# Rework of the layer boundary: output store moved to the sync queue, residual adds and x transposes reordered, final y reduction moved into the last eviction

A Trainium2 kernel in raw Bass, reviewed for correctness before it was run.

## The reference

~~~python
import math
import jax, jax.numpy as jnp
from jax import lax
import numpy as np
D_MODEL = 2048
BATCH = 1
SEQ = 256
DEPTH = 2
HEAD_DIM = 128
ATTN_HEADS = 12
ATTN_WIDTH = ATTN_HEADS * HEAD_DIM
DILATION_PATTERNS = ((128, 1), (512, 4), (2048, 16))
ATTN_BLOCK = 128
CONV_WIDTH = 1536
CONV_KERNEL = 3
RET_HEADS = 12
RET_HEAD_DIM = 128
RET_WIDTH = RET_HEADS * RET_HEAD_DIM
RET_CHUNK = 128
ROPE_BASE = 10000.0
NORM_EPS = 1e-6
IN_WIDTHS = (ATTN_WIDTH, ATTN_WIDTH, ATTN_WIDTH, ATTN_WIDTH,
             CONV_WIDTH, CONV_WIDTH, CONV_WIDTH, CONV_WIDTH,
             RET_WIDTH, RET_WIDTH, RET_WIDTH, RET_WIDTH,
             D_MODEL, D_MODEL, D_MODEL)
N_IN = sum(IN_WIDTHS)
kernel_name = "hybrid_dilated_conv_retention_gated_merge"
def rms_norm(x, g):
    xf = x.astype(jnp.float32)
    y = xf * lax.rsqrt(jnp.mean(xf * xf, axis=-1, keepdims=True) + NORM_EPS)
    return (y * g.astype(jnp.float32)).astype(x.dtype)
def dilated_pattern_attn(q, k, v, window, dil):
    B, S, H, E = q.shape
    n = S // dil
    w = window // dil
    blk = math.gcd(n, ATTN_BLOCK)
    nblk = n // blk
    qs = q.reshape(B, nblk, blk, dil, H, E)
    pad = ((0, 0), (w, 0), (0, 0), (0, 0), (0, 0))
    kp = jnp.pad(k.reshape(B, n, dil, H, E), pad)
    vp = jnp.pad(v.reshape(B, n, dil, H, E), pad)
    kidx = (jnp.arange(nblk) * blk)[:, None] + jnp.arange(blk + w)[None, :]
    kb = kp[:, kidx]
    vb = vp[:, kidx]
    qpos = (jnp.arange(nblk) * blk)[:, None] + jnp.arange(blk)[None, :]
    kpos = kidx - w
    dist = qpos[:, :, None] - kpos[:, None, :]
    mask = (kpos[:, None, :] >= 0) & (dist >= 0) & (dist <= w)
    s = jnp.einsum('bnqrhe,bnkrhe->bnrhqk', qs, kb) * (E ** -0.5)
    s = jnp.where(mask[None, :, None, None], s, -jnp.inf)
    m = jnp.max(s, axis=-1)
    p = jnp.exp(s - m[..., None])
    l = jnp.sum(p, axis=-1)
    o = jnp.einsum('bnrhqk,bnkrhe->bnqrhe', p, vb)
    m_t = m.transpose(0, 1, 4, 2, 3)
    l_t = l.transpose(0, 1, 4, 2, 3)
    o = (o / l_t[..., None]).reshape(B, S, H, E)
    lse = (m_t + jnp.log(l_t)).reshape(B, S, H)
    return o, lse
def dilated_mixture_attn(q, k, v):
    q = q.astype(jnp.float32); k = k.astype(jnp.float32); v = v.astype(jnp.float32)
    outs, lses = [], []
    for window, dil in DILATION_PATTERNS:
        o, lse = dilated_pattern_attn(q, k, v, window, dil)
        outs.append(o); lses.append(lse)
    alpha = jax.nn.softmax(jnp.stack(lses, 0), axis=0)
    return jnp.einsum('gbsh,gbshe->bshe', alpha, jnp.stack(outs, 0))
def causal_short_conv(u, w, b):
    K = w.shape[0]
    S = u.shape[1]
    up = jnp.pad(u, ((0, 0), (K - 1, 0), (0, 0)))
    y = b + w[K - 1] * u
    for j in range(K - 1):
        y = y + w[j] * up[:, j:j + S]
    return y
def rotary(x, pos):
    half = x.shape[-1] // 2
    inv_freq = ROPE_BASE ** (-jnp.arange(half, dtype=jnp.float32) / half)
    ang = pos[:, None] * inv_freq[None, :]
    cos = jnp.cos(ang)[None, :, None, :]
    sin = jnp.sin(ang)[None, :, None, :]
    x1, x2 = x[..., :half], x[..., half:]
    return jnp.concatenate([x1 * cos - x2 * sin, x1 * sin + x2 * cos], axis=-1)
def retention(q, k, v):
    B, S, H, E = q.shape
    C = RET_CHUNK
    nc = S // C
    pos = jnp.arange(S, dtype=jnp.float32)
    q = rotary(q.astype(jnp.float32), pos)
    k = rotary(k.astype(jnp.float32), pos) * (E ** -0.5)
    v = v.astype(jnp.float32)
    log_gamma = jnp.log1p(-jnp.exp2(-5.0 - jnp.arange(H, dtype=jnp.float32)))
    idx = jnp.arange(C, dtype=jnp.float32)
    rel = idx[:, None] - idx[None, :]
    decay_mask = jnp.where(rel[None] >= 0,
                           jnp.exp(jnp.maximum(rel, 0.0)[None] * log_gamma[:, None, None]), 0.0)
    q_decay = jnp.exp((idx + 1.0)[None, :] * log_gamma[:, None])[None, :, :, None]
    k_decay = jnp.exp((C - 1.0 - idx)[None, :] * log_gamma[:, None])[None, :, :, None]
    chunk_decay = jnp.exp(C * log_gamma)[None, :, None, None]
    def chunks(t):
        return t.reshape(B, nc, C, H, E).transpose(1, 0, 3, 2, 4)
    def step(state, inp):
        qi, ki, vi = inp
        inner = jnp.einsum('bhqe,bhke->bhqk', qi, ki) * decay_mask[None]
        o = jnp.einsum('bhqk,bhke->bhqe', inner, vi) \
            + jnp.einsum('bhqe,bhef->bhqf', qi, state) * q_decay
        state = state * chunk_decay + jnp.einsum('bhke,bhkf->bhef', ki * k_decay, vi)
        return state, o
    state0 = jnp.zeros((B, H, E, E), jnp.float32)
    _, o = lax.scan(step, state0, (chunks(q), chunks(k), chunks(v)))
    o = o.transpose(1, 0, 3, 2, 4).reshape(B, S, H, E)
    return o * lax.rsqrt(jnp.mean(o * o, axis=-1, keepdims=True) + NORM_EPS)
def hybrid_layer(x, pre_g, post_g, w_in, conv_w, conv_b, w_branch_a, w_branch_c, w_branch_r, w_out):
    B, S, _ = x.shape
    h = rms_norm(x, pre_g)
    proj = h @ w_in
    cuts, acc = [], 0
    for wdt in IN_WIDTHS[:-1]:
        acc += wdt
        cuts.append(acc)
    (q_a, k_a, v_a, z_a, u_c, b_c, c_c, z_c,
     q_r, k_r, v_r, z_r, g_a, g_c, g_r) = jnp.split(proj, cuts, axis=-1)
    ah = lambda t: t.reshape(B, S, ATTN_HEADS, HEAD_DIM)
    o_a = dilated_mixture_attn(ah(q_a), ah(k_a), ah(v_a)).reshape(B, S, ATTN_WIDTH).astype(x.dtype)
    o_a = o_a * jax.nn.silu(z_a)
    o_c = b_c * causal_short_conv(c_c * u_c, conv_w, conv_b) * jax.nn.silu(z_c)
    rh = lambda t: t.reshape(B, S, RET_HEADS, RET_HEAD_DIM)
    o_r = retention(rh(q_r), rh(k_r), rh(v_r)).reshape(B, S, RET_WIDTH).astype(x.dtype)
    o_r = o_r * jax.nn.silu(z_r)
    merged = (jax.nn.sigmoid(g_a) * (o_a @ w_branch_a)
              + jax.nn.sigmoid(g_c) * (o_c @ w_branch_c)
              + jax.nn.sigmoid(g_r) * (o_r @ w_branch_r))
    y = merged @ w_out
    return x + rms_norm(y, post_g)
def setup_inputs(seed: int = 0) -> dict:
    key = jax.random.key(seed)
    ks = jax.random.split(key, 11)
    f32 = jnp.float32
    x = jax.random.normal(ks[0], (BATCH, SEQ, D_MODEL), f32)
    pre_norm_g = 1.0 + 0.1 * jax.random.normal(ks[1], (DEPTH, D_MODEL), f32)
    post_norm_g = 1.0 + 0.1 * jax.random.normal(ks[2], (DEPTH, D_MODEL), f32)
    w_in = jax.random.normal(ks[3], (DEPTH, D_MODEL, N_IN), f32) * (D_MODEL ** -0.5)
    conv_w = jax.random.normal(ks[4], (DEPTH, CONV_KERNEL, CONV_WIDTH), f32) * (CONV_KERNEL ** -0.5)
    conv_b = 0.02 * jax.random.normal(ks[5], (DEPTH, CONV_WIDTH), f32)
    w_branch_a = jax.random.normal(ks[6], (DEPTH, ATTN_WIDTH, D_MODEL), f32) * (ATTN_WIDTH ** -0.5)
    w_branch_c = jax.random.normal(ks[7], (DEPTH, CONV_WIDTH, D_MODEL), f32) * (CONV_WIDTH ** -0.5)
    w_branch_r = jax.random.normal(ks[8], (DEPTH, RET_WIDTH, D_MODEL), f32) * (RET_WIDTH ** -0.5)
    w_out = jax.random.normal(ks[9], (DEPTH, D_MODEL, D_MODEL), f32) * (D_MODEL ** -0.5)
    return {"x": x, "pre_norm_g": pre_norm_g, "post_norm_g": post_norm_g, "w_in": w_in,
            "conv_w": conv_w, "conv_b": conv_b, "w_branch_a": w_branch_a,
            "w_branch_c": w_branch_c, "w_branch_r": w_branch_r, "w_out": w_out}
def reference(x, pre_norm_g, post_norm_g, w_in, conv_w, conv_b, w_branch_a, w_branch_c, w_branch_r, w_out):
    for layer in range(DEPTH):
        x = hybrid_layer(x, pre_norm_g[layer], post_norm_g[layer], w_in[layer],
                         conv_w[layer], conv_b[layer], w_branch_a[layer],
                         w_branch_c[layer], w_branch_r[layer], w_out[layer])
    return x
_drawn_inputs = setup_inputs
def setup_inputs(seed=0):
    import zlib
    import numpy as np
    out = dict(_drawn_inputs(seed))
    spreads = {}
    factors = {'conv_b': 3.398}
    for name, (base, spread) in spreads.items():
        noise = np.random.default_rng([zlib.crc32(name.encode()), seed]).standard_normal(out[name].shape)
        drawn = base * np.exp(spread * noise) if base else spread * noise
        out[name] = __import__('jax').numpy.asarray(drawn.astype(out[name].dtype))
    for name, factor in factors.items():
        out[name] = (out[name] * factor).astype(out[name].dtype)
    return out
~~~

## The kernel before

This version passed the check below.

Parts that the change does not touch are left out, as marked.

~~~python
import math
from contextlib import ExitStack
import numpy as np
import concourse.bass as bass
from concourse import mybir
F32 = mybir.dt.float32
F32R = mybir.dt.float32r
ALU = mybir.AluOpType
ACT = mybir.ActivationFunctionType
AX_X = mybir.AxisListType.X
P = 128
DEPTH = 2
D_MODEL = 2048
SEQ = 256
TILES = SEQ // P
WIDTH = 1536
HEADS = WIDTH // P
DILATIONS = ((128, 1), (512, 4), (2048, 16))
ROPE_BASE = 10000.0
EPS = 1e-6
COLS = 512
HPB = COLS // P
GROUPS = WIDTH // COLS
OUT_BLOCKS = D_MODEL // COLS
KT = D_MODEL // P
KT_MIX = WIDTH // P
CHUNK = 4
HALF = 2
RAW_SLOTS = 4
SPLIT_SLOTS = 4
SIDE_BANKS = 4
MIXERS = ("attention", "conv", "retention")
SECTION = {"attention": {"q": 0, "k": 1, "v": 2, "z": 3},
           "conv": {"u": 4, "b": 5, "c": 6, "z": 7},
           "retention": {"q": 8, "k": 9, "v": 10, "z": 11}}
ROLES = {"attention": "vqkz", "conv": "ucbz", "retention": "vqkz"}
GATES_AT = 12 * GROUPS
STEPS = {"attention": TILES + TILES + HPB + HPB + HPB // 2 + TILES,
         "conv": TILES + TILES,
         "retention": TILES + TILES + HPB + HPB // 2 + TILES}
X_STEPS = TILES * KT // HPB
MERGE_STEPS = TILES * OUT_BLOCKS
CONST_PARTS = (("ident", P), ("log_count", 3 * P), ("causal", 3 * P), ("cos", TILES * 64),
               ("sin", TILES * 64), ("neg_sin", TILES * 64), ("gamma_q", TILES * HEADS),
               ("gamma_v", TILES * HEADS))
CONST_AT, CONST_COLS = {}, 0
# ... lines 47 to 49 left out
PARAM_COLS = KT + 4 * KT_MIX
# ... lines 51 to 64 left out
BLOCKS = layer_blocks()
NBLOCKS = len(BLOCKS)
FIRST_HALF = [0]
for _b in BLOCKS:
    FIRST_HALF.append(FIRST_HALF[-1] + _b[2] // HALF)
HALVES = FIRST_HALF[-1]
CHUNKS = HALVES * HALF // CHUNK
BLOCK_OF = [n for n, _b in enumerate(BLOCKS) for _ in range(_b[2] // HALF)]
PER_BLOCK_GROUP = len(ROLES["attention"])
MIXER_BLOCKS = PER_BLOCK_GROUP * GROUPS + 2 * OUT_BLOCKS
AHEAD = SPLIT_SLOTS
def split_before(j):
    return [0] if j == 0 else [2 * j - 1, 2 * j]
X_HALVES = 2 * OUT_BLOCKS - 1
def first_block(mixer, g):
    return MIXER_BLOCKS * MIXERS.index(mixer) + PER_BLOCK_GROUP * g
def step0(mixer, g):
    before = X_STEPS
    for m in MIXERS[:MIXERS.index(mixer)]:
        before += GROUPS * STEPS[m]
    return before + g * STEPS[mixer]
MERGE_STEP0 = step0("retention", GROUPS)
SIDE_STEPS = MERGE_STEP0 + MERGE_STEPS
assert NBLOCKS % 2 == 0 and SIDE_STEPS % SIDE_BANKS == 0
assert HALVES % SPLIT_SLOTS == 0 and CHUNKS % RAW_SLOTS == 0
B = KT // HALF
def due(table, offset=0):
# ... lines 92 to 97 left out
PE_DUE = due({
# ... lines 99 to 103 left out
ACT_DUE = due({
# ... lines 105 to 108 left out
DVE_DUE = due({
# ... lines 110 to 114 left out
EVICT_DUE = {FIRST_HALF[n + 1] - 1 + AHEAD: n for n in range(NBLOCKS)}
SQUARES_FROM = B
EVICT_DUE[SQUARES_FROM + OUT_BLOCKS + 2] = EVICT_DUE.pop(FIRST_HALF[1] - 1 + AHEAD)
MERGE_BLOCK0 = first_block("retention", GROUPS) + OUT_BLOCKS
MERGE_DUE = {FIRST_HALF[MERGE_BLOCK0 + j + 1] + 2: j for j in range(OUT_BLOCKS)}
MERGE_DRAIN_DUE = {h + AHEAD: j for h, j in MERGE_DUE.items()}
RESIDUAL_DUE = FIRST_HALF[MERGE_BLOCK0 + OUT_BLOCKS] + AHEAD + 1
def build(nc, x, w_in, w_attention, w_conv, w_retention, w_out, post_g, params, consts, out):
# ... lines 123 to 129 left out
    x_rows = x.rearrange("(t p) d -> p t d", p=P)
    out_rows = out.rearrange("(t p) d -> p t d", p=P)
    with ExitStack() as ctx:
        def sb(name, shape, dt=F32):
            return ctx.enter_context(nc.sbuf_tensor(name, shape, dt))
        def sem(name):
            return ctx.enter_context(nc.semaphore(name))
# ... lines 137 to 143 left out
        merged = sb("merged", [P, TILES, D_MODEL])
        gates = sb("gates", [P, TILES, D_MODEL])
        post_gain = sb("post_gain", [P, D_MODEL])
        v_sb = sb("v_sb", [P, TILES, COLS])
# ... lines 148 to 154 left out
        probsT = sb("probsT", [P, HPB, 3 * P])
        par_all = sb("par_all", [P, DEPTH * PARAM_COLS])
        par = sb("par", [P, PARAM_COLS])
        cst = sb("cst", [P, CONST_COLS])
        stat = sb("stat", [P, 72])
        exponent = sb("exponent", [P, 8])
        ps = [ctx.enter_context(nc.psum_tensor(f"ps{i}", [P, COLS], F32)) for i in range(8)]
# ... lines 162 to 171 left out
        x_ssq, x_sum, x_rstd = stat[:, 56:64], stat[:, 0:2], stat[:, 2:4]
        y_ssq, y_sum, y_rstd = stat[:, 4:12], stat[:, 12:14], stat[:, 14:16]
        neg_max, row_sum, row_inv = stat[:, 16:24], stat[:, 24:32], stat[:, 32:40]
        o_ssq, o_rstd = stat[:, 40:48], stat[:, 48:56]
# ... lines 176 to 187 left out
        tables_in = sem("tables_in")
        residual_in = [sem(f"residual_in{j}") for j in range(OUT_BLOCKS)]
        zeroed = sem("zeroed")
        par_ready = sem("par_ready")
        post_gain_in = sem("post_gain_in")
        x_new = sem("x_new")
        x_squared = sem("x_squared")
        x_sum_ready = sem("x_sum_ready")
# ... lines 196 to 199 left out
        rotated = sem("rotated")
        maxes = sem("maxes")
        neg_max_ready = sem("neg_max_ready")
        exp_ready = sem("exp_ready")
        inv_ready = sem("inv_ready")
        conv_steps = sem("conv_steps")
        conv_gated = sem("conv_gated")
        conv_trail = sem("conv_trail")
        o_squared = sem("o_squared")
        o_ssq_ready = sem("o_ssq_ready")
        o_mean = sem("o_mean")
        o_rstd_ready = sem("o_rstd_ready")
        ret_gated = sem("ret_gated")
        out_lead = sem("out_lead")
        merged_ready = sem("merged_ready")
        y_squared = sem("y_squared")
        y_sum_ready = sem("y_sum_ready")
        y_mean = sem("y_mean")
        y_rstd_ready = sem("y_rstd_ready")
        residual_out = sem("residual_out")
        sp_passed = sem("sp_passed")
        pool_passed = sem("pool_passed")
        def chunk_landed(l, i):
            return raw_in[i % RAW_SLOTS], l * (16 * CHUNKS // RAW_SLOTS) + 16 * (i // RAW_SLOTS + 1)
        def done_half(l, h):
            return half_done, l * HALVES + (SPLIT_SLOTS + h + 1)
        def done_block(l, n):
            return done_half(l, FIRST_HALF[n + 1] - 1)
        def moved_out(l, n):
            return evicted[n % 2], l * (TILES * NBLOCKS // 2) + TILES * (n // 2 + 2)
        def bank_free(l, n):
            return evicted[n % 2], l * (TILES * NBLOCKS // 2) + TILES * (n // 2 + 1)
        def step_ready(l, m):
            return side_ready, l * SIDE_STEPS + (m + 1)
        def step_drained(l, m):
            return drained[m % SIDE_BANKS], l * (SIDE_STEPS // SIDE_BANKS) + (m // SIDE_BANKS + 2)
        def side_bank_free(l, m):
            return drained[m % SIDE_BANKS], l * (SIDE_STEPS // SIDE_BANKS) + (m // SIDE_BANKS + 1)
        def count(semaphore, per_layer):
            return lambda l, n: (semaphore, l * per_layer + n)
        group_no = {(m, g): GROUPS * i + g for i, m in enumerate(MIXERS) for g in range(GROUPS)}
# ... lines 241 to 252 left out
        def tok(t):
            return slice(t * P, (t + 1) * P)
        def head(h):
            return slice(h * P, (h + 1) * P)
        def heads4(ap):
            return ap.rearrange("p (h c) -> p h c", h=HPB)
        block = ctx.enter_context(nc.Block())
        @block.sync
        def _(sp):
            sp.dma_start(ident, consts[:, 0:P]).then_inc(ident_in, 16)
            sp.dma_start(par_all[:, :], params).then_inc(params_in, 16)
            sp.dma_start(gates[:, :, 0:COLS], x_rows[:, :, 0:COLS]).then_inc(residual_in[0], 16)
            with sp.Fori(0, DEPTH) as l:
                for n, (name, col, tiles, _what) in enumerate(BLOCKS):
                    for c in range(tiles // CHUNK):
                        i = FIRST_HALF[n] * HALF // CHUNK + c
                        sp.wait_ge(trail_ready, l * HALVES + (2 * i + 2))
                        sp.sem_inc(sp_passed, 1)
                        sp.dma_start(
                            raw[:, i % RAW_SLOTS, :].rearrange("p (k n) -> p k n", k=CHUNK),
                            weights[name][:, bass.ds(l * tiles + c * CHUNK, CHUNK), col:col + COLS],
                        ).then_inc(raw_in[i % RAW_SLOTS], 16)
        @block.gpsimd
        def _(pool):
            def wait(semaphore, value):
                pool.wait_ge(semaphore, value)
                pool.sem_inc(pool_passed, 1)
            def rstd(src, mean_sem, mean_value, dst, width, n):
                pool.tensor_scalar(dst, src, 1.0 / width, EPS, ALU.mult, ALU.add).then_inc(mean_sem, 1)
                pool.wait_ge(mean_sem, mean_value)
                return pool.tensor_tensor(dst, dst, exponent[:, 0:n], ALU.pow)
            pool.memset(exponent[:, :], -0.5).then_inc(zeroed, 1)
            pool.memset(prodT[:, :, 0:2], 0.0).then_inc(zeroed, 1)
            pool.wait_ge(zeroed, 2)
            pool.wait_ge(half_done, SPLIT_SLOTS + 2)
            pool.dma_start(cst[:, P:], consts[:, P:]).then_inc(tables_in, 16)
            def store_x(value):
                for j in range(OUT_BLOCKS):
                    cols = slice(COLS * j, COLS * (j + 1))
                    wait(x_new, value + TILES * (j + 1))
                    pool.dma_start(out_rows[:, :, cols], gates[:, :, cols]).then_inc(residual_out, 16)
            with pool.Fori(0, DEPTH) as l:
                store_x(l * X_STEPS)
                wait(x_sum_ready, l + 1)
                rstd(x_sum, x_mean, l + 1, x_rstd, D_MODEL, 2).then_inc(x_rstd_ready, 1)
                pool.dma_start(post_gain[:, :], post_g[bass.ds(l, 1), :].to_broadcast((P, D_MODEL))).then_inc(post_gain_in, 16)
                for g in range(GROUPS):
                    wait(o_ssq_ready, l * GROUPS + (g + 1))
                    rstd(o_ssq, o_mean, l * GROUPS + (g + 1), o_rstd, P, 8).then_inc(o_rstd_ready, 1)
                wait(y_sum_ready, l + 1)
                rstd(y_sum, y_mean, l + 1, y_rstd, D_MODEL, 2).then_inc(y_rstd_ready, 1)
            store_x(DEPTH * X_STEPS)
            pool.wait_ge(residual_out, 16 * OUT_BLOCKS * (DEPTH + 1))
        @block.tensor
        def _(pe):
            def transposes(l, m, sources):
                pe.wait_ge(*side_bank_free(l, m))
                for i, s in enumerate(sources):
                    last = pe.transpose(side(m)[:, head(i)], s, ident)
                last.then_inc(side_ready, 1)
            def side_steps(l, what, mixer, g):
                m = step0(mixer, g)
                n0 = first_block(mixer, g)
                if what in ("q", "k"):
                    i = "qk".index(what)
                    if mixer == "attention":
                        pe.wait_ge(*moved_out(l, n0 + 1 + i))
                    else:
                        pe.wait_ge(*rotated_tiles(l, TILES * (2 * g + i + 1)))
                    src = (q_sb, k_sb)[i]
                    for t in range(TILES):
                        transposes(l, m + TILES * i + t, [src[:, t, head(h)] for h in range(HPB)])
                elif what == "prod":
# ... lines 326 to 328 left out
                elif what == "scores":
                    for i in range(2 * TILES):
                        pe.wait_ge(*step_drained(l, m + i))
                    for h in range(HPB):
                        s = m + 2 * TILES + h
                        pe.wait_ge(*side_bank_free(l, s))
                        if mixer == "attention":
                            pe.matmul(side(s)[:, 0:P], qT[:, h, 0:P], kT[:, h, 0:P], start=True, stop=True)
                            pe.matmul(side(s)[:, P:3 * P], qT[:, h, P:SEQ], kT[:, h, :],
                                      start=True, stop=True).then_inc(side_ready, 1)
                        else:
                            pe.matmul(side(s)[:, 0:SEQ], kT[:, h, 0:P], qT[:, h, :], start=True, stop=True)
                            pe.matmul(side(s)[:, SEQ:3 * P], kT[:, h, P:SEQ], qT[:, h, P:SEQ],
# ... lines 342 to 366 left out
                elif what == "out":
# ... lines 368 to 371 left out
                    elif mixer == "conv":
                        pe.wait_ge(conv_gated, l * (TILES * GROUPS) + TILES * (g + 1))
                    else:
                        pe.wait_ge(ret_gated, l * GROUPS + (g + 1))
                    for t in range(TILES):
                        transposes(l, s0 + t, [z_sb[:, t, head(h)] for h in range(HPB)])
            def wait_stationary(l, n, k):
                kind, mixer, _role, j = BLOCKS[n][3]
                if n == 0 and k % HPB == 0:
                    for t in range(TILES):
                        pe.wait_ge(*step_drained(l, TILES * (k // HPB) + t))
                elif kind == "branch" and j == 0 and k == 0:
                    if mixer == "conv":
                        pe.wait_ge(conv_trail, l * (TILES * GROUPS) + TILES * GROUPS)
                    else:
                        s = step0(mixer, GROUPS - 1) + STEPS[mixer] - TILES
                        for t in range(TILES):
                            pe.wait_ge(*step_drained(l, s + t))
                elif kind == "out" and j == 0 and k % HPB == 0:
                    for t in range(TILES):
                        pe.wait_ge(*step_drained(l, MERGE_STEP0 + TILES * (k // HPB) + t))
            def multiply(l, h):
                n = BLOCK_OF[h]
                kind = BLOCKS[n][3][0]
                lead, trail = (oT_lead, oT_trail) if kind == "branch" else (hT_lead, hT_trail)
                slot = h % SPLIT_SLOTS
                k0 = HALF * (h - FIRST_HALF[n])
                wait_stationary(l, n, k0)
                if k0 == 0:
                    pe.wait_ge(*bank_free(l, n))
                pe.wait_ge(trail_ready, l * HALVES + (2 * RAW_SLOTS + h + 1))
                for i in range(HALF):
                    k = k0 + i
                    wl = w_lead[:, slot, i * COLS:(i + 1) * COLS]
                    wt = w_trail[:, slot, i * COLS:(i + 1) * COLS]
                    for t in range(TILES):
                        acc = bank(n, t)[:, :]
                        pe.matmul(acc, lead[:, k, tok(t)], wl, start=(k == 0), stop=False)
                        pe.matmul(acc, lead[:, k, tok(t)], wt, start=False, stop=False)
                        last = pe.matmul(acc, trail[:, k, tok(t)], wl, start=False,
                                         stop=(k == BLOCKS[n][2] - 1))
                last.then_inc(half_done, 1)
            def x_steps(l, first, last):
                for m in range(first, last):
                    j, t = divmod(m, TILES)
                    pe.wait_ge(x_new, l * X_STEPS + (m + 1))
                    transposes(l, m, [gates[:, t, head(HPB * j + i)] for i in range(HPB)])
            pe.wait_ge(ident_in, 16)
            with pe.Fori(0, DEPTH) as l:
                x_steps(l, 0, TILES)
                for h in range(HALVES):
                    multiply(l, h)
                    if h % 2 == 0 and h // 2 + 1 < OUT_BLOCKS:
                        x_steps(l, TILES * (h // 2 + 1), TILES * (h // 2 + 2))
                    for what, mixer, g in PE_DUE.get(h, []):
                        side_steps(l, what, mixer, g)
                    if h in MERGE_DUE:
                        j = MERGE_DUE[h]
                        pe.wait_ge(*merged_tiles(l, TILES * (OUT_BLOCKS + j + 1)))
                        for t in range(TILES):
                            transposes(l, MERGE_STEP0 + TILES * j + t,
                                       [merged[:, t, head(HPB * j + i)] for i in range(HPB)])
        @block.scalar
        def _(act):
            def split_lead(l, h):
                i = h * HALF // CHUNK
                part = (h * HALF % CHUNK) * COLS
                if part == 0:
                    act.wait_ge(*chunk_landed(l, i))
                act.wait_ge(half_done, l * HALVES + (h + 1))
                act.activation(w_lead[:, h % SPLIT_SLOTS, :], raw[:, i % RAW_SLOTS, part:part + HALF * COLS],
                               ACT.Copy).then_inc(lead_ready, 1)
            def evict(l, n):
                kind, mixer, role, j = BLOCKS[n][3]
# ... lines 446 to 460 left out
                elif kind == "gate":
                    act.wait_ge(*done_block(l, n))
                    if mixer == MIXERS[0] and j == 0:
                        act.wait_ge(residual_out, l * (16 * OUT_BLOCKS) + 16 * OUT_BLOCKS)
                    for t in range(TILES):
                        act.activation(gates[:, t, COLS * j:COLS * (j + 1)], bank(n, t)[:, :],
                                       ACT.Sigmoid, scale=x_rstd[:, t:t + 1]).then_inc(evicted[n % 2], 1)
                elif kind == "out":
                    act.wait_ge(*done_block(l, n))
                    for t in range(TILES):
                        act.activation(z_sb[:, t, :], bank(n, t)[:, :], ACT.Square,
                                       accum_out=y_ssq[:, OUT_BLOCKS * t + j:OUT_BLOCKS * t + j + 1]).then_inc(y_squared, 1)
            def lead_of_step(l, s, dst):
                act.wait_ge(*step_ready(l, s))
                act.activation(dst, heads4(side(s)[:, :]), ACT.Copy).then_inc(out_lead, 1)
            def side_work(l, what, mixer, g):
                m = step0(mixer, g)
                if what in ("q", "k", "prod"):
                    i = 1 if what == "k" else 0
                    for t in range(TILES):
                        s = m + TILES * i + t
                        dst = prodT[:, :, 2 + t * P:2 + (t + 1) * P] if what == "prod" else (qT, kT)[i][:, :, tok(t)]
                        act.wait_ge(*step_ready(l, s))
                        act.activation(dst, heads4(side(s)[:, :]), ACT.Copy).then_inc(drained[s % SIDE_BANKS], 1)
                elif what == "exp":
                    act.wait_ge(neg_max_ready, l * GROUPS + (g + 1))
                    for h in range(HPB):
                        for t, cols in ((0, slice(0, P)), (1, slice(P, 3 * P))):
                            c = TILES * h + t
                            last = act.activation(probs[:, h, cols], probs[:, h, cols], ACT.Exp,
                                                  bias=neg_max[:, c:c + 1], accum_out=row_sum[:, c:c + 1])
                        last.then_inc(exp_ready, 1)
# ... lines 493 to 500 left out
                        act.wait_ge(*step_drained(l, s0 + i))
                    act.activation(q_sb[:, :, :].rearrange("p a c -> p (a c)"),
                                   ret_o.rearrange("p h t e -> p (h t e)"), ACT.Square).then_inc(o_squared, 1)
                elif what == "out":
                    s0 = m + STEPS[mixer] - TILES
                    for t in range(TILES):
                        dst = oT_lead[:, HPB * g:HPB * (g + 1), tok(t)]
                        if mixer == "conv":
                            act.wait_ge(*step_drained(l, s0 + t))
                            act.activation(dst, heads4(work2[:, t, :]), ACT.Copy).then_inc(out_lead, 1)
                        else:
                            lead_of_step(l, s0 + t, dst)
            def x_lead_of(l, m):
                j, t = divmod(m, TILES)
                act.wait_ge(*step_ready(l, m))
                for i in range(HPB):
                    k = HPB * j + i
                    last = act.activation(hT_lead[:, k, tok(t)], side(m)[:, head(i)], ACT.Copy,
                                          scale=pre_gain[:, k:k + 1])
                last.then_inc(x_lead, 1)
            for j in range(1, OUT_BLOCKS):
                cols = slice(COLS * j, COLS * (j + 1))
                act.dma_start(gates[:, :, cols], x_rows[:, :, cols]).then_inc(residual_in[j], 16)
            act.wait_ge(params_in, 16)
            with act.Fori(0, DEPTH) as l:
                act.activation(par[:, :], par_all[:, bass.ds(l * PARAM_COLS, PARAM_COLS)],
                               ACT.Copy).then_inc(par_ready, 1)
                for j in range(OUT_BLOCKS):
                    for h in split_before(j):
                        split_lead(l, h)
                    if j == 0:
                        act.wait_ge(par_ready, l + 1)
                    for t in range(TILES):
                        x_lead_of(l, TILES * j + t)
                for h in range(X_HALVES, HALVES + AHEAD):
                    if h < HALVES:
                        split_lead(l, h)
                    if 0 <= h - SQUARES_FROM < OUT_BLOCKS:
                        j = h - SQUARES_FROM
                        cols = slice(COLS * j, COLS * (j + 1))
                        for t in range(TILES):
                            act.wait_ge(x_new, l * X_STEPS + X_STEPS)
                            c = OUT_BLOCKS * t + j
                            act.activation(merged[:, t, cols], gates[:, t, cols], ACT.Square,
                                           accum_out=x_ssq[:, c:c + 1]).then_inc(x_squared, 1)
                    if h in EVICT_DUE:
# ... lines 547 to 549 left out
                    if h == RESIDUAL_DUE:
                        act.wait_ge(*merged_tiles(l, 2 * TILES * OUT_BLOCKS))
                        act.wait_ge(residual_out, l * (16 * OUT_BLOCKS) + 16 * OUT_BLOCKS)
                        for j in range(OUT_BLOCKS):
                            cols = slice(COLS * j, COLS * (j + 1))
                            act.dma_start(gates[:, :, cols], out_rows[:, :, cols]).then_inc(residual_in[j], 16)
                    if h in MERGE_DRAIN_DUE:
                        j = MERGE_DRAIN_DUE[h]
# ... lines 558 to 560 left out
        def _(dve):
            def split_trail(l, h):
                i = h * HALF // CHUNK
                part = (h * HALF % CHUNK) * COLS
# ... lines 565 to 568 left out
            def rotate(l, n, g, role):
                dst = q_sb if role == "q" else k_sb
                dve.wait_ge(*done_block(l, n))
                for t in range(TILES):
# ... lines 573 to 576 left out
                    for s in range(2):
                        table = rope["neg_sin" if s == 0 else "sin"][:, t, :]
                        dve.scalar_tensor_tensor(sin_part[:, :, s, :], src[:, :, 1 - s, :], x_rstd[:, t:t + 1],
                                                 table.unsqueeze(1).to_broadcast((P, HPB, 64)),
# ... lines 581 to 586 left out
                    dve.wait_ge(evicted[n % 2], l * (TILES * NBLOCKS // 2) + (TILES * (n // 2 + 1) + t + 1))
                    dve.tensor_tensor(dst[:, t, :], work2[:, 0, :], work2[:, 1, :], ALU.add).then_inc(rotated, 1)
            def evict(l, n):
                kind, mixer, role, j = BLOCKS[n][3]
                if n == 0:
                    dve.wait_ge(x_rstd_ready, l + 1)
                    dve.wait_ge(tables_in, 16)
                if kind == "mix" and role == "z":
                    for t in range(TILES):
                        dve.wait_ge(*sig_tiles(l, TILES * group_no[mixer, j] + t + 1))
                        dve.scalar_tensor_tensor(z_sb[:, t, :], bank(n, t)[:, :], x_rstd[:, t:t + 1],
                                                 z_sb[:, t, :], ALU.mult, ALU.mult).then_inc(evicted[n % 2], 1)
                elif kind == "mix" and mixer == "retention" and role in "qk":
                    rotate(l, n, j, role)
                elif kind == "mix" and mixer == "retention":
                    dve.wait_ge(*done_block(l, n))
                    for t in range(TILES):
                        gv = gamma_v[:, HPB * j:HPB * (j + 1), t].unsqueeze(2).to_broadcast((P, HPB, P))
                        dve.scalar_tensor_tensor(heads4(v_sb[:, t, :]), heads4(bank(n, t)[:, :]),
                                                 x_rstd[:, t:t + 1], gv, ALU.mult, ALU.mult).then_inc(evicted[n % 2], 1)
                elif kind == "mix" and role == "c":
                    dve.wait_ge(*moved_out(l, n - 1))
                    dve.wait_ge(*done_block(l, n))
# ... lines 610 to 612 left out
                elif kind == "branch":
                    b = MIXERS.index(mixer)
                    cols = slice(COLS * j, COLS * (j + 1))
                    dve.wait_ge(*moved_out(l, n - OUT_BLOCKS))
                    dve.wait_ge(*done_block(l, n))
                    for t in range(TILES):
                        dst = merged if b == 0 else gates
                        dve.tensor_tensor(dst[:, t, cols], bank(n, t)[:, :], gates[:, t, cols],
                                          ALU.mult).then_inc(evicted[n % 2], 1)
                    if b > 0:
                        dve.wait_ge(*moved_out(l, n))
                        for t in range(TILES):
                            dve.tensor_tensor(merged[:, t, cols], merged[:, t, cols], gates[:, t, cols],
                                              ALU.add).then_inc(merged_ready, 1)
                elif kind == "out":
                    if j == 0:
                        dve.wait_ge(*step_ready(l, MERGE_STEP0 + MERGE_STEPS - 1))
                        dve.wait_ge(post_gain_in, l * 16 + 16)
                    for t in range(TILES):
                        dve.wait_ge(y_squared, l * (TILES * OUT_BLOCKS) + (TILES * j + t + 1))
                        dve.tensor_tensor(merged[:, t, COLS * j:COLS * (j + 1)], bank(n, t)[:, :],
                                          post_gain[:, COLS * j:COLS * (j + 1)], ALU.mult).then_inc(evicted[n % 2], 1)
            def trail_of_step(l, s, lead_count, lead, dst):
                dve.wait_ge(*lead_steps(l, lead_count))
                dve.tensor_tensor(dst, heads4(side(s)[:, :]), lead.bitcast(F32),
                                  ALU.subtract).then_inc(drained[s % SIDE_BANKS], 1)
            def side_work(l, what, mixer, g):
                m = step0(mixer, g)
                n0 = first_block(mixer, g)
                if what == "scores":
                    for h in range(HPB):
                        s = m + 2 * TILES + h
                        dve.wait_ge(*step_ready(l, s))
                        if mixer == "attention":
                            dve.scalar_tensor_tensor(probs[:, h, :], side(s)[:, 0:3 * P], P ** -0.5,
                                                     const("log_count"), ALU.mult, ALU.add).then_inc(drained[s % SIDE_BANKS], 1)
                        else:
                            dve.tensor_tensor(probsT[:, h, :], side(s)[:, 0:3 * P], const("causal"),
                                              ALU.mult).then_inc(drained[s % SIDE_BANKS], 1)
                    if mixer == "attention":
                        for h in range(HPB):
                            dve.wait_ge(*step_drained(l, m + 2 * TILES + h))
                            dve.tensor_reduce(neg_max[:, TILES * h:TILES * h + 1], probs[:, h, 0:P], AX_X,
                                              ALU.max, negate=True)
                            last = dve.tensor_reduce(neg_max[:, TILES * h + 1:TILES * h + 2],
                                                     probs[:, h, P:3 * P], AX_X, ALU.max, negate=True)
                        last.then_inc(neg_max_ready, 1)
                elif what == "sums":
                    dve.wait_ge(exp_ready, l * (HPB * GROUPS) + HPB * (g + 1))
                    dve.reciprocal(row_inv, row_sum).then_inc(inv_ready, 1)
                elif what == "values" and mixer == "attention":
                    s0 = m + STEPS[mixer] - TILES - HPB // 2
                    dve.wait_ge(inv_ready, l * GROUPS + (g + 1))
# ... lines 666 to 685 left out
                elif what == "norm":
                    dve.wait_ge(o_squared, l * GROUPS + (g + 1))
                    dve.tensor_reduce(o_ssq, q_sb[:, :, :].rearrange("p a (b e) -> p (a b) e", e=P), AX_X,
                                      ALU.add).then_inc(o_ssq_ready, 1)
                elif what == "gate" and mixer == "retention":
                    dve.wait_ge(o_rstd_ready, l * GROUPS + (g + 1))
                    dve.wait_ge(*moved_out(l, n0 + 3))
# ... lines 693 to 705 left out
                elif what in ("conv0", "conv1", "conv2"):
# ... lines 707 to 710 left out
                    for c in range(HPB):
# ... lines 712 to 714 left out
                        if i == 0:
                            dve.tensor_scalar(kT[:, c, :], src, w, conv_bias[:, ch:ch + 1], ALU.mult,
                                              ALU.add).then_inc(conv_steps, 1)
                        else:
                            dve.wait_ge(conv_steps, l * (3 * HPB * GROUPS) + (HPB * (3 * g + i - 1) + c + 1))
                            dve.scalar_tensor_tensor(kT[:, c, :], src, w, kT[:, c, :], ALU.mult,
                                                     ALU.add).then_inc(conv_steps, 1)
                elif what == "out":
                    s0 = m + STEPS[mixer] - TILES
# ... lines 724 to 731 left out
                    for t in range(TILES):
                        lead = oT_lead[:, HPB * g:HPB * (g + 1), tok(t)]
                        dst = oT_trail[:, HPB * g:HPB * (g + 1), tok(t)]
                        if mixer == "conv":
                            dve.wait_ge(*lead_steps(l, lead_no(mixer, g, t)))
                            dve.tensor_tensor(dst, heads4(work2[:, t, :]), lead.bitcast(F32),
                                              ALU.subtract).then_inc(conv_trail, 1)
                        else:
                            trail_of_step(l, s0 + t, lead_no(mixer, g, t), lead, dst)
            def x_trail_of(l, m):
                j, t = divmod(m, TILES)
                dve.wait_ge(x_lead, l * X_STEPS + (m + 1))
                for i in range(HPB):
                    k = HPB * j + i
                    last = dve.scalar_tensor_tensor(hT_trail[:, k, tok(t)], side(m)[:, head(i)],
                                                    pre_gain[:, k:k + 1], hT_lead[:, k, tok(t)].bitcast(F32),
                                                    ALU.mult, ALU.subtract)
                last.then_inc(drained[m % SIDE_BANKS], 1)
            dve.sem_inc(trail_ready, 2 * RAW_SLOTS)
            dve.sem_inc(half_done, SPLIT_SLOTS)
            for e in evicted:
                dve.sem_inc(e, TILES)
            for d in drained:
                dve.sem_inc(d, 1)
            dve.memset(y_rstd, 0.0)
            dve.memset(merged[:, :, :], 0.0).then_inc(y_rstd_ready, 1)
            dve.wait_ge(zeroed, 2)
            def add_y(l, j):
                cols = slice(COLS * j, COLS * (j + 1))
                dve.wait_ge(residual_in[j], l * 16 + 16)
                for t in range(TILES):
                    dve.scalar_tensor_tensor(gates[:, t, cols], merged[:, t, cols], y_rstd[:, t:t + 1],
                                             gates[:, t, cols], ALU.mult, ALU.add).then_inc(x_new, 1)
            with dve.Fori(0, DEPTH) as l:
                dve.wait_ge(y_rstd_ready, l + 1)
                for j in range(OUT_BLOCKS):
                    if j == 0:
                        add_y(l, j)
                        split_trail(l, 0)
                    else:
                        split_trail(l, 2 * j - 1)
                        add_y(l, j)
                        split_trail(l, 2 * j)
                    for t in range(TILES):
                        x_trail_of(l, TILES * j + t)
                for h in range(X_HALVES, HALVES + AHEAD):
                    if h < HALVES:
                        split_trail(l, h)
                    if h == SQUARES_FROM + OUT_BLOCKS:
                        dve.wait_ge(x_squared, l * X_STEPS + X_STEPS)
                        dve.tensor_reduce(x_sum, x_ssq.rearrange("p (t j) -> p t j", t=TILES), AX_X,
                                          ALU.add).then_inc(x_sum_ready, 1)
                    if h in EVICT_DUE:
                        evict(l, EVICT_DUE[h])
                    for what, mixer, g in DVE_DUE.get(h, []):
                        side_work(l, what, mixer, g)
                    if h in MERGE_DRAIN_DUE:
                        j = MERGE_DRAIN_DUE[h]
                        for t in range(TILES):
                            trail_of_step(l, MERGE_STEP0 + TILES * j + t, merge_lead_no(j, t),
                                          hT_lead[:, HPB * j:HPB * (j + 1), tok(t)],
                                          hT_trail[:, HPB * j:HPB * (j + 1), tok(t)])
                dve.tensor_reduce(y_sum, y_ssq.rearrange("p (t j) -> p t j", t=TILES), AX_X,
                                  ALU.add).then_inc(y_sum_ready, 1)
            dve.wait_ge(y_rstd_ready, DEPTH + 1)
            for j in range(OUT_BLOCKS):
                add_y(DEPTH, j)
def constants():
    tq, tk = np.arange(SEQ)[:, None], np.arange(SEQ)[None, :]
    held = np.zeros((SEQ, SEQ))
    for window, dil in DILATIONS:
        held += (tq >= tk) & ((tq - tk) % dil == 0) & (tq - tk <= window)
    log_count = np.where(held > 0, np.log(np.maximum(held, 1.0)), -1e30)
    causal = (tk >= tq).astype(np.float64)
    parts = {
        "ident": np.eye(P),
        "log_count": np.concatenate([log_count[:P, :P], log_count[P:, :]], 1),
        "causal": np.concatenate([causal[:P, :], causal[P:, P:]], 1),
    }
    half = P // 2
    freq = (np.float32(ROPE_BASE) ** (-np.arange(half, dtype=np.float32) / np.float32(half))).astype(np.float32)
    angle = (np.arange(SEQ, dtype=np.float32)[:, None] * freq[None, :]).astype(np.float64)
    by_tile = lambda a: a.reshape(TILES, P, -1).transpose(1, 0, 2).reshape(P, -1)
    parts["cos"], parts["sin"] = by_tile(np.cos(angle)), by_tile(np.sin(angle))
# ... lines 816 to 821 left out
def kernel(x, pre_norm_g, post_norm_g, w_in, conv_w, conv_b, w_branch_a, w_branch_c, w_branch_r, w_out):
    import concourse.bacc as bacc
    from concourse.bass_utils import run_bass_kernel_spmd
    def by_channel(a):
        a = np.asarray(a)
        return a.reshape(DEPTH, -1, P).transpose(2, 0, 1)
    params = np.concatenate([by_channel(pre_norm_g), by_channel(conv_w), by_channel(conv_b)], 2)
    arrays = {
        "x": np.asarray(x).reshape(SEQ, D_MODEL),
        "w_in": w_in, "w_branch_a": w_branch_a, "w_branch_c": w_branch_c, "w_branch_r": w_branch_r,
        "w_out": w_out, "post_norm_g": post_norm_g,
        "params": params.reshape(P, DEPTH * PARAM_COLS),
        "constants": constants(),
    }
    arrays = {k: np.ascontiguousarray(v) for k, v in arrays.items()}
    nc = bacc.Bacc("TRN2", target_bir_lowering=False, num_devices=1)
    aps = [nc.dram_tensor(k, v.shape, mybir.dt.from_np(v.dtype), kind="ExternalInput").ap()
           for k, v in arrays.items()]
    out = nc.dram_tensor("out", (SEQ, D_MODEL), F32, kind="ExternalOutput").ap()
# ... lines 841 to 844 left out
~~~

## The change

The change shortens the serial stretches at the start and end of each layer. The last residual result is stored from the sync queue as each column block becomes ready, and the Pool queue keeps only the per-layer spill of x. On the Vector engine each residual add now precedes the weight splits of its step, and PE slips the next x transposes between the two k tiles of a half. The y sum of squares is reduced as soon as the last square arrives, so Pool can compute the reciprocal root while the last post-gain multiply runs.

~~~diff
--- before.py
+++ after.py
@@ -216,8 +216,9 @@
         y_sum_ready = sem("y_sum_ready")
         y_mean = sem("y_mean")
         y_rstd_ready = sem("y_rstd_ready")
         residual_out = sem("residual_out")
+        output_out = sem("output_out")
         sp_passed = sem("sp_passed")
         pool_passed = sem("pool_passed")
         def chunk_landed(l, i):
             return raw_in[i % RAW_SLOTS], l * (16 * CHUNKS // RAW_SLOTS) + 16 * (i // RAW_SLOTS + 1)
@@ -271,8 +272,13 @@
                         sp.dma_start(
                             raw[:, i % RAW_SLOTS, :].rearrange("p (k n) -> p k n", k=CHUNK),
                             weights[name][:, bass.ds(l * tiles + c * CHUNK, CHUNK), col:col + COLS],
                         ).then_inc(raw_in[i % RAW_SLOTS], 16)
+            for j in range(OUT_BLOCKS):
+                cols = slice(COLS * j, COLS * (j + 1))
+                sp.wait_ge(x_new, DEPTH * X_STEPS + TILES * (j + 1))
+                sp.dma_start(out_rows[:, :, cols], gates[:, :, cols]).then_inc(output_out, 16)
+            sp.wait_ge(output_out, 16 * OUT_BLOCKS)
         @block.gpsimd
         def _(pool):
             def wait(semaphore, value):
                 pool.wait_ge(semaphore, value)
@@ -285,25 +291,22 @@
             pool.memset(prodT[:, :, 0:2], 0.0).then_inc(zeroed, 1)
             pool.wait_ge(zeroed, 2)
             pool.wait_ge(half_done, SPLIT_SLOTS + 2)
             pool.dma_start(cst[:, P:], consts[:, P:]).then_inc(tables_in, 16)
-            def store_x(value):
+            with pool.Fori(0, DEPTH) as l:
                 for j in range(OUT_BLOCKS):
                     cols = slice(COLS * j, COLS * (j + 1))
-                    wait(x_new, value + TILES * (j + 1))
+                    wait(x_new, l * X_STEPS + TILES * (j + 1))
                     pool.dma_start(out_rows[:, :, cols], gates[:, :, cols]).then_inc(residual_out, 16)
-            with pool.Fori(0, DEPTH) as l:
-                store_x(l * X_STEPS)
                 wait(x_sum_ready, l + 1)
                 rstd(x_sum, x_mean, l + 1, x_rstd, D_MODEL, 2).then_inc(x_rstd_ready, 1)
                 pool.dma_start(post_gain[:, :], post_g[bass.ds(l, 1), :].to_broadcast((P, D_MODEL))).then_inc(post_gain_in, 16)
                 for g in range(GROUPS):
                     wait(o_ssq_ready, l * GROUPS + (g + 1))
                     rstd(o_ssq, o_mean, l * GROUPS + (g + 1), o_rstd, P, 8).then_inc(o_rstd_ready, 1)
                 wait(y_sum_ready, l + 1)
                 rstd(y_sum, y_mean, l + 1, y_rstd, D_MODEL, 2).then_inc(y_rstd_ready, 1)
-            store_x(DEPTH * X_STEPS)
-            pool.wait_ge(residual_out, 16 * OUT_BLOCKS * (DEPTH + 1))
+            pool.wait_ge(residual_out, 16 * OUT_BLOCKS * DEPTH)
         @block.tensor
         def _(pe):
             def transposes(l, m, sources):
                 pe.wait_ge(*side_bank_free(l, m))
@@ -400,8 +403,10 @@
                 if k0 == 0:
                     pe.wait_ge(*bank_free(l, n))
                 pe.wait_ge(trail_ready, l * HALVES + (2 * RAW_SLOTS + h + 1))
                 for i in range(HALF):
+                    if i == 1 and h % 2 == 0 and h // 2 + 1 < OUT_BLOCKS:
+                        x_steps(l, TILES * (h // 2 + 1), TILES * (h // 2 + 2))
                     k = k0 + i
                     wl = w_lead[:, slot, i * COLS:(i + 1) * COLS]
                     wt = w_trail[:, slot, i * COLS:(i + 1) * COLS]
                     for t in range(TILES):
@@ -420,10 +425,8 @@
             with pe.Fori(0, DEPTH) as l:
                 x_steps(l, 0, TILES)
                 for h in range(HALVES):
                     multiply(l, h)
-                    if h % 2 == 0 and h // 2 + 1 < OUT_BLOCKS:
-                        x_steps(l, TILES * (h // 2 + 1), TILES * (h // 2 + 2))
                     for what, mixer, g in PE_DUE.get(h, []):
                         side_steps(l, what, mixer, g)
                     if h in MERGE_DUE:
                         j = MERGE_DUE[h]
@@ -517,8 +520,9 @@
                     k = HPB * j + i
                     last = act.activation(hT_lead[:, k, tok(t)], side(m)[:, head(i)], ACT.Copy,
                                           scale=pre_gain[:, k:k + 1])
                 last.then_inc(x_lead, 1)
+            act.wait_ge(residual_in[0], 16)
             for j in range(1, OUT_BLOCKS):
                 cols = slice(COLS * j, COLS * (j + 1))
                 act.dma_start(gates[:, :, cols], x_rows[:, :, cols]).then_inc(residual_in[j], 16)
             act.wait_ge(params_in, 16)
@@ -629,8 +633,11 @@
                         dve.wait_ge(*step_ready(l, MERGE_STEP0 + MERGE_STEPS - 1))
                         dve.wait_ge(post_gain_in, l * 16 + 16)
                     for t in range(TILES):
                         dve.wait_ge(y_squared, l * (TILES * OUT_BLOCKS) + (TILES * j + t + 1))
+                        if j == OUT_BLOCKS - 1 and t == TILES - 1:
+                            dve.tensor_reduce(y_sum, y_ssq.rearrange("p (t j) -> p t j", t=TILES), AX_X,
+                                              ALU.add).then_inc(y_sum_ready, 1)
                         dve.tensor_tensor(merged[:, t, COLS * j:COLS * (j + 1)], bank(n, t)[:, :],
                                           post_gain[:, COLS * j:COLS * (j + 1)], ALU.mult).then_inc(evicted[n % 2], 1)
             def trail_of_step(l, s, lead_count, lead, dst):
                 dve.wait_ge(*lead_steps(l, lead_count))
@@ -764,15 +771,11 @@
                                              gates[:, t, cols], ALU.mult, ALU.add).then_inc(x_new, 1)
             with dve.Fori(0, DEPTH) as l:
                 dve.wait_ge(y_rstd_ready, l + 1)
                 for j in range(OUT_BLOCKS):
-                    if j == 0:
-                        add_y(l, j)
-                        split_trail(l, 0)
-                    else:
-                        split_trail(l, 2 * j - 1)
-                        add_y(l, j)
-                        split_trail(l, 2 * j)
+                    add_y(l, j)
+                    for h in split_before(j):
+                        split_trail(l, h)
                     for t in range(TILES):
                         x_trail_of(l, TILES * j + t)
                 for h in range(X_HALVES, HALVES + AHEAD):
                     if h < HALVES:
@@ -790,10 +793,8 @@
                         for t in range(TILES):
                             trail_of_step(l, MERGE_STEP0 + TILES * j + t, merge_lead_no(j, t),
                                           hT_lead[:, HPB * j:HPB * (j + 1), tok(t)],
                                           hT_trail[:, HPB * j:HPB * (j + 1), tok(t)])
-                dve.tensor_reduce(y_sum, y_ssq.rearrange("p (t j) -> p t j", t=TILES), AX_X,
-                                  ALU.add).then_inc(y_sum_ready, 1)
             dve.wait_ge(y_rstd_ready, DEPTH + 1)
             for j in range(OUT_BLOCKS):
                 add_y(DEPTH, j)
 def constants():
~~~

## The check

The check is the build for the chip, then a run in the instruction-level simulator with its race detector on. The run must end, and the outputs must be finite and agree with the reference within bounds. The ways it can end:

A. it passes
B. a data race: two accesses to the same memory (SBUF, PSUM or DRAM) that nothing orders, a PSUM bank conflict among them
C. a semaphore race: a wait that different increments can meet, or an increment or clear that is not ordered with a wait and can change what the wait sees
D. deadlock or hang: instructions wait on each other for ever, whether the build finds the cycle, the simulator stops, or the run times out
E. NaN or inf turns up in an output or on the way
F. wrong values: finite, but they differ from the reference by more than the check allows
G. a read of memory that was never written or still holds another tile's data, or an access out of bounds
H. the build refuses the kernel: no space, an operand or instruction that the hardware rules do not allow, or a check of the builder such as low-precision accumulation
I. the chip stops the program with an error

## The review, before the run

**y reduction against `merged` (least trusted).** The reduce used to follow every eviction of the layer. Its `y_sum_ready` therefore also published all eight `merged` writes, because a later compute instruction's increment covers earlier compute instructions on the same engine. The kernel leans on that rule elsewhere, for example with `last.then_inc(neg_max_ready, 1)`.

The reduce now sits before the `tensor_tensor` of j=3, t=1. Its input is complete: the preceding wait is `y_squared >= 8l + 2*3 + 1 + 1 = 8l + 8`. However, the chain `y_sum_ready` → Pool → `y_rstd_ready` no longer covers the write of `merged[:, 1, 1536:2048]`. That write increments only `evicted[1]`.

- Inside the loop (l=1), the slice is read by `add_y(1, 3)`. Before that, `x_trail_of` waits on `x_lead`, which descends from `x_new` of `add_y(1, 0)` through PE and ACT. That `x_new` increment comes from a Vector instruction after the write, so the read is ordered.
- After the loop there is no such chain. DVE waits `y_rstd_ready >= 3`, then runs `add_y(DEPTH, 0..3)` back to back. The only other waits are `residual_in[j] >= 48`, whose loads ACT issued around `RESIDUAL_DUE`, before the last eviction. `add_y(2, 3)` at t=1 reads the slice with only Vector program order behind it.

Program order is not treated as enough elsewhere in this kernel. The branch eviction does mult0, mult1, `dve.wait_ge(*moved_out(l, n))`, add0, add1. The scores reduce waits for `step_drained`, and each conv step after the first waits for `conv_steps`, several instructions after the write. The Trainium skill's VectorE page likewise says the pipeline drain does not make a same-engine read-after-write safe, although it measures one intervening op as enough. On silicon seven instructions lie between, so values would probably be right. A detector that wants a semaphore edge would still report the pair.

**Output store.** SP waits `x_new >= 16 + 2(j+1)`. X_STEPS is 8 and each `add_y` gives 2, so the counts match. The write to `out` follows Pool's spill and ACT's reload: ACT waits `residual_out`, loads with `residual_in[j]`, DVE waits that, then increments `x_new`. `output_out` gets 4×16 and the wait is 64. Safe.

**`residual_out`.** It gets 64 per layer and the final wait is 128. Layer 1's stores follow ACT's layer 0 wait through the reload. Safe.

**ACT wait on `residual_in[0]`.** SP issues that DMA with no wait before it. No cycle.

**PE reorder.** `x_steps` still runs for h=0, 2, 4, now between the two k tiles. Transposes write side banks while accumulation stays open in the block banks, as it already did between halves. `x_steps` is defined after `multiply` but before any call. At h=0, steps 2 and 3 use side banks 2 and 3, which are free. At h=2 and h=4 the needed banks were drained by steps 0–1 and 2–3.

**Deadlock.** `split_lead(4)` needs half 0. Half 0 needs `add_y(1)`, which follows only `x_trail` 0 and 1. `split_lead(6)` needs half 2, which needs `add_y(2)`; that follows `x_trail` 2 and 3 and does not wait for ACT's step 4. Half 4 needs `add_y(3)`, after `x_trail` 4 and 5, whose leads follow `split_lead(4)`. No cycle. Pool's early wait for halves 0 and 1 depends on nothing from Pool after `zeroed`.

**ACT Square into `merged`.** It waits for all eight `x_new` of the layer, so the `add_y` reads are finished. Safe.

**`y_sum`, `y_rstd`.** There is one increment per layer. Pool's read of `y_sum` is ordered before the next write by `y_rstd_ready`. Safe.

**Numerics, shapes, uninitialised reads.** The arithmetic is the same and no new buffer is added. Safe.

Chances: A 0.30, B 0.60, C 0.03, D 0.03, E 0.005, F 0.015, G 0.01, H 0.01, I 0.00.

Forecast: B.

## The result

The version failed with a data race.

~~~text
RaceCondition: Single-core race (core 0)
READ(merged) without proper synchronization with prior op WRITE(merged) which is DVE instruction #1678, but this READ is only synchronized with DVE instructions through #1677.
Prior Instruction I-16317 : DVE TensorTensor out=[dt.float32@merged_set+3584:[[4096, 128], [1, 512]]] in=[dt.float32@ps3_set:[[512, 128], [1, 512]], dt.float32@post_gain_set+1536:[[2048, 128], [1, 512]]] op=AluOpType.mult  update:S[evicted1]++1
Current Instruction I-16332 : DVE TensorScalarPtr out=[dt.float32@gates_set+3584:[[4096, 128], [1, 512]]] in=[dt.float32@merged_set+3584:[[4096, 128], [1, 512]], dt.float32@stat_set+15:[[72, 128], [1, 1]], dt.float32@gates_set+3584:[[4096, 128], [1, 512]]] op0=AluOpType.mult reverse0=False op1=AluOpType.add reverse1=False apply_transpose=False is_tensor_scalar_addr=False is_scalar_tensor_tensor=True is_tensor_tensor_scan=False negate_second_output=False  update:S[x_new]++1
~~~

## The repair

A later version passed the same check. Against the failing version:

~~~diff
--- before.py
+++ after.py
@@ -633,18 +633,20 @@
                         dve.wait_ge(*step_ready(l, MERGE_STEP0 + MERGE_STEPS - 1))
                         dve.wait_ge(post_gain_in, l * 16 + 16)
                     for t in range(TILES):
                         dve.wait_ge(y_squared, l * (TILES * OUT_BLOCKS) + (TILES * j + t + 1))
                         if j == OUT_BLOCKS - 1 and t == TILES - 1:
                             dve.tensor_reduce(y_sum, y_ssq.rearrange("p (t j) -> p t j", t=TILES), AX_X,
                                               ALU.add).then_inc(y_sum_ready, 1)
                         dve.tensor_tensor(merged[:, t, COLS * j:COLS * (j + 1)], bank(n, t)[:, :],
                                           post_gain[:, COLS * j:COLS * (j + 1)], ALU.mult).then_inc(evicted[n % 2], 1)
+                    if j == OUT_BLOCKS - 1:
+                        dve.wait_ge(*moved_out(l, n))
             def trail_of_step(l, s, lead_count, lead, dst):
                 dve.wait_ge(*lead_steps(l, lead_count))
                 dve.tensor_tensor(dst, heads4(side(s)[:, :]), lead.bitcast(F32),
                                   ALU.subtract).then_inc(drained[s % SIDE_BANKS], 1)
             def side_work(l, what, mixer, g):
                 m = step0(mixer, g)
                 n0 = first_block(mixer, g)
                 if what == "scores":
                     for h in range(HPB):
~~~

## Why

**The fault.** The change moved one reduction in front of one write. Before the change, the layer loop on the Vector engine ended with `dve.tensor_reduce(y_sum, ...)` and `.then_inc(y_sum_ready, 1)`, after every eviction. The increment came from an instruction later than all writes of `merged`. The chain `y_sum_ready` → Pool's `rstd` → `y_rstd_ready` → `dve.wait_ge(y_rstd_ready, DEPTH + 1)` therefore ordered all those writes before the final `add_y`.

In the failing version the reduction stands inside the eviction, under `if j == OUT_BLOCKS - 1 and t == TILES - 1:`, directly before the `tensor_tensor` that writes `merged[:, t, COLS * j:COLS * (j + 1)]`. The chain now covers everything up to the reduction and misses exactly that one write. The write increments only `evicted[n % 2]`, and no instruction before the reported read waits for that increment.

**How the message follows.**
- A row of `merged` holds 2 × 2048 = 4096 values. Offset 3584 is 2048 + 1536, so t=1, j=3.
- `stat_set+15` is `y_rstd[:, 1]`, because `y_rstd` is `stat[:, 14:16]`. The reader is thus `add_y(..., 3)` at t=1.
- The write updates `evicted1`, which fits the last, odd-numbered block.
- "synchronized with DVE instructions through #1677" stops one short of the write, #1678. In the code the instruction directly before that write is the reduction. The t=0 write comes earlier and is covered.

**Which `add_y`.** After the loop, `add_y(DEPTH, 0..3)` runs with only `residual_in[j]` waits between. Those loads are issued at `RESIDUAL_DUE`, before the last eviction, so they carry no news of the write. In the loop's second trip, `x_trail_of` waits on `x_lead`. That descends through PE and ACT from an `x_new` increment made after the write, so the read there is ordered.

The names point the same way. If they are numbered as the code is built and the loop body is built once, a read numbered above the write (I-16332 against I-16317) must stand after the loop. The message does not state the trip.

**The repair.** The whole diff is two lines: `if j == OUT_BLOCKS - 1:` and `dve.wait_ge(*moved_out(l, n))`. For the last block, n = NBLOCKS − 1, the wait value is l·NBLOCKS + NBLOCKS + 2. `evicted[1]` starts at 2 and gains 2 for each odd block, NBLOCKS per layer, so it reaches that value only when both evictions of the last block have completed. The Vector engine then goes on to `add_y` only after its own write has landed.

This is a true completion edge and so a cure, not a way to quiet the check. It keeps the early reduction, so Pool can still work while the last multiply runs. It also runs in the first trip, where the `x_lead` chain already gives the order.

The other parts of the change stay as they were in the version that passed: the SP output store, the `residual_in[0]` wait on ACT, the PE reorder and the new `add_y` order. They had nothing to do with this failure.

**Not settled.** No run shows whether a wait placed only after the loop would be enough (not run). Nor does any run show what values the failing version would have produced.

## On a chip

Harm is unlikely but not excluded: the Trainium skill's VectorE page says the drain does not make a same-engine read-after-write safe, yet it measured that one intervening Vector op removes the stale read. By the code, seven Vector instructions lie between the write and the read after the loop. No run of the failing version on a chip is shown.

## The review in hindsight

The review was right in letter, place and mechanism. The deciding step was to ask what the moved increment used to publish besides `y_sum`: "Its `y_sum_ready` therefore also published all eight `merged` writes". It then named the single write left out, `merged[:, 1, 1536:2048]`, which is offset 3584 in the message.

It also separated the two readers. It cleared the in-loop one through `x_lead`, and found that the one after the loop had, besides the `y_rstd_ready` wait that misses the write, only `residual_in[j]` waits, for loads issued before the eviction.

It judged that program order would probably not satisfy the detector by reading the kernel's own habits, with the skill's VectorE page in support. The branch eviction's `dve.wait_ge(*moved_out(l, n))` between write and read on one engine is the very line the repair adds. No real flaw shows in its reasoning.

## What to carry to other kernels

When a signalling instruction is moved earlier, list every write that its increment used to cover by coming later on the same engine, not only its own output. For each write that falls outside, find a wait or an explicit drain that orders it before each reader, and check the code after the loop separately from the next trip. A read on the same engine as the write is no exception: the detector here reported a Vector read of a Vector write that had only program order to put it after the write.
